# A change to a kernel

A Trainium2 kernel in raw Bass. Each change is traced through the code before it is run; then its result is given, and at the end why.

## The inputs

From the reference program:

~~~python
D_MODEL = 1024
BATCH = 1
SEQ = 512
DEPTH = 1
DEC_BATCH = 1
DEC_SEQ = 32
PAST_LEN = 256
CHUNK = 64
REC_BLOCK = CHUNK // 4
HG_HEADS = 4
HG_DK = 128
HG_DV = 128
GDN_HEADS = 4
GDN_DK = 128
GDN_DV = 128
CONV_W = 4
D_FF = -(-(8 * D_MODEL) // (3 * 256)) * 256
N_MOD = 6
EPS = 1e-6
HG_QK = HG_HEADS * HG_DK
HG_V = HG_HEADS * HG_DV
GDN_QK = GDN_HEADS * GDN_DK
GDN_V = GDN_HEADS * GDN_DV
CONV_CH = 2 * GDN_QK + GDN_V
IN_SIZES = (HG_QK, HG_QK, HG_V, HG_V, GDN_QK, GDN_QK, GDN_V, GDN_HEADS, GDN_HEADS, GDN_V, D_MODEL, D_MODEL)
D_IN = 2 * HG_QK + 2 * HG_V + 2 * GDN_QK + 2 * GDN_V + 2 * GDN_HEADS + 2 * D_MODEL
kernel_name = "hybrid_hgrn2_gdn_streaming_step"
_drawn_inputs = setup_inputs
def setup_inputs(seed: int = 0) -> dict:
    key = jax.random.key(seed)
    ks = jax.random.split(key, 24)
    nrm = lambda k, shape, scale: jax.random.normal(k, shape, jnp.float32) * scale
    dt = jnp.exp(jax.random.uniform(ks[15], (DEPTH, GDN_HEADS), jnp.float32, math.log(1e-3), math.log(1e-1)))
    return {
        "x_prompt": nrm(ks[0], (BATCH, SEQ, D_MODEL), 1.0),
        "x_sample": nrm(ks[1], (DEC_BATCH, DEC_SEQ, D_MODEL), 1.0),
        "state_hgrn": nrm(ks[2], (DEPTH, DEC_BATCH, HG_HEADS, HG_DK, HG_DV), 0.5),
        "state_gdn": nrm(ks[3], (DEPTH, DEC_BATCH, GDN_HEADS, GDN_DK, GDN_DV), 0.1),
        "state_conv": nrm(ks[4], (DEPTH, DEC_BATCH, CONV_W - 1, CONV_CH), 1.0),
        "c_prompt": nrm(ks[5], (BATCH, D_MODEL), 1.0),
        "c_sample": nrm(ks[6], (DEC_BATCH, D_MODEL), 1.0),
        "w_ada": nrm(ks[7], (DEPTH, D_MODEL, N_MOD * D_MODEL), 0.5 * D_MODEL ** -0.5),
        "b_ada": nrm(ks[8], (DEPTH, N_MOD * D_MODEL), 0.02),
        "norm_mix": 1.0 + nrm(ks[9], (DEPTH, D_MODEL), 0.02),
        "w_in": nrm(ks[10], (DEPTH, D_MODEL, D_IN), D_MODEL ** -0.5),
        "hg_lb": nrm(ks[11], (DEPTH, HG_QK), 1.0),
        "hg_norm": 1.0 + nrm(ks[12], (DEPTH, HG_DV), 0.02),
        "conv_w": nrm(ks[13], (DEPTH, CONV_W, CONV_CH), CONV_W ** -0.5),
        "gdn_a_log": jnp.log(jax.random.uniform(ks[14], (DEPTH, GDN_HEADS), jnp.float32, 1.0, 16.0)),
        "gdn_dt_bias": dt + jnp.log(-jnp.expm1(-dt)),
        "gdn_norm": 1.0 + nrm(ks[16], (DEPTH, GDN_DV), 0.02),
        "w_proj_a": nrm(ks[17], (DEPTH, HG_V, D_MODEL), HG_V ** -0.5),
        "w_proj_b": nrm(ks[18], (DEPTH, GDN_V, D_MODEL), GDN_V ** -0.5),
        "w_out": nrm(ks[19], (DEPTH, D_MODEL, D_MODEL), D_MODEL ** -0.5),
        "norm_ffn": 1.0 + nrm(ks[20], (DEPTH, D_MODEL), 0.02),
        "w_up": nrm(ks[21], (DEPTH, D_MODEL, 2 * D_FF), D_MODEL ** -0.5),
        "w_down": nrm(ks[22], (DEPTH, D_FF, D_MODEL), D_FF ** -0.5),
        "final_norm": 1.0 + nrm(ks[23], (D_MODEL,), 0.02),
    }
def setup_inputs(seed=0):
    import zlib
    import numpy as np
    out = dict(_drawn_inputs(seed))
    spreads = {}
    factors = {'state_hgrn': 4.965, 'hg_norm': 8.0, 'gdn_norm': 8.0, 'norm_ffn': 8.0, 'final_norm': 2.903}
    for name, (base, spread) in spreads.items():
        noise = np.random.default_rng([zlib.crc32(name.encode()), seed]).standard_normal(out[name].shape)
        drawn = base * np.exp(spread * noise) if base else spread * noise
        out[name] = jnp.asarray(drawn.astype(out[name].dtype))
    for name, factor in factors.items():
        out[name] = (out[name] * factor).astype(out[name].dtype)
    return out
~~~

## The kernel

This version passes the check below. Parts that the changes do not touch are left out, as marked.

~~~python
from contextlib import ExitStack
import numpy as np
import concourse.bass as bass
from concourse import mybir
F32 = mybir.dt.float32
F32R = mybir.dt.float32r
U32 = mybir.dt.uint32
ALU = mybir.AluOpType
ACT = mybir.ActivationFunctionType
P = 128
D = 1024
KD = D // P
SEQ, DEC = 512, 32
TOK = SEQ + DEC
HALF = TOK // 2
NH = 4
CONV_W = 4
D_FF = 2816
KF = D_FF // P
QUAD = 32
# ... lines 21 to 23 left out
N_CHUNK = SEQ // P
CHUNKS = N_CHUNK + 1
FILLS = [(0, 1), (2, 3), (4,)]
QSCALE = float(P) ** -0.5
EARLY = 4
THIRDS = [range(0, 3), range(3, 6), range(6, KD)]
# ... lines 30 to 45 stand in the diff
BETWEEN = [
    (('g_x', 0, 0), 1), (('g_y', 0, 2), 1), (('g_y', 0, 4), 4), (('g_y', 0, 6), 2), (('g_u', 0, 0), 3),
# ... lines 48 to 67 left out
ROW = TOK + 8
# ... lines 69 to 76 left out
    def __init__(self, w, nk, src, k0, group, first, last, m=P, cols=None):
        self.w, self.nk, self.src, self.k0, self.group = w, nk, src, k0, group
        self.first, self.last, self.m, self.cols = first, last, m, cols or m
def make_plan(t):
    jobs, groups, plan, quicks = [], [], [], []
    def tile(w, c0, m=P):
        return w[:, c0:c0 + m].rearrange("(k p) m -> p k m", p=P)
    def add(kind, arg, parts):
        g = len(groups)
        for n, part in enumerate(parts):
# ... lines 87 to 92 left out
        add(kind, arg, [dict(w=tile(t["w_in"], c0), nk=KD, src="h", k0=0)])
    def do(name, *arg):
        plan.append((name, *arg))
# ... lines 96 to 142 left out
        left = list(parts)
# ... lines 144 to 159 left out
        plan.extend(s for s in steps if s[0] not in ("job", "half"))
# ... lines 161 to 188 left out
    gagb = lambda: add("gagb", 0, [dict(w=t["w_in"][:, 3584:3584 + 2 * NH].rearrange("(k p) m -> p k m", p=P),
                                         nk=KD, src="h", k0=0, m=QUAD + NH, cols=2 * NH)])
# ... lines 191 to 250 left out
    for k, m, inside, after in (("b", EARLY - 1, O_ORDER[0:1], O_ORDER[1:3]), ("a", EARLY, O_ORDER[3:4], O_ORDER[4:6]),
                                ("b", EARLY, O_ORDER[6:7], O_ORDER[7:8])):
# ... lines 253 to 266 left out
    for m in range(KD):
        add("out", m, [dict(w=tile(t["w_out"], m * P), nk=KD, src="y", k0=0)])
    plan.insert(len(plan) - 1, ("split", len(jobs) + 1))
# ... lines 270 to 275 stand in the diff
        for c0 in (0, D_FF):
# ... lines 277 to 285 stand in the diff
            nxt = u + 1 if u < us[-1] else None
            for p in range(len(PRODUCTS)):
# ... lines 288 to 322 left out
            if nxt is not None:
                do("q_hi", nxt, 3)
                do("q_lo", nxt, 3)
# ... lines 326 to 328 left out
        do("q_alo", us[-1])
# ... lines 330 to 352 stand in the diff
        add("down", m, [dict(w=t["w_down"][k0 * P:(k0 + nk) * P, m * P:(m + 1) * P].rearrange("(k p) m -> p k m", p=P),
                             nk=nk, src="a", k0=k0) for k0, nk in ((PART, KD), (PART + KD, KF - PART - KD))])
# ... lines 355 to 360 left out
        plan.extend(s for s in steps if s[0] == "job")
# ... lines 362 to 371 left out
        while plan[at][0] not in stops:
# ... lines 373 to 393 left out
        if plan[n][0] in ("g_norm", "onorm"):
# ... lines 395 to 406 left out
    for before, count in BETWEEN:
        at = next(i for i, x in enumerate(plan) if key(x) == before)
# ... lines 409 to 430 left out
def build(nc, t, outs):
    jobs, groups, plan, quicks = make_plan(t)
# ... lines 433 to 441 left out
    for kind, _, _ in groups:
# ... lines 443 to 445 left out
    split = [i for i in range(len(jobs)) if i not in quick_at]
# ... lines 447 to 451 left out
    ending = len(groups) - 1
# ... lines 453 to 460 left out
    order = [nth(n) for n in range(len(plan))]
# ... lines 462 to 466 left out
    with ctx:
        def sb(name, shape, dt=F32):
            return ctx.enter_context(nc.sbuf_tensor(name, shape, dt))
        def sem(name):
            return ctx.enter_context(nc.semaphore(name))
# ... lines 472 to 479 left out
        mod = sb("mod", [P, 6 * KD, 2])
        gain = sb("gain", [P, 2, KD])
# ... lines 482 to 488 left out
        h_hi = sb("h_hi", [P, KD, ROW], F32R)
        h_lo = sb("h_lo", [P, KD, ROW], F32R)
# ... lines 491 to 495 left out
        val = sb("val", [P, 2, TOK])
        base = (nc.sbuf_base + 31) // 32 * 32
        room = 229344 - base
        where = dict(rec=base, mix=base, ffn=base)
        def at(phase, name, shape, dt=F32, off=None):
            if off is None:
                off = where[phase]
                where[phase] = off + (int(np.prod(shape[1:])) * 4 + 31) // 32 * 32
                assert where[phase] <= base + room, (phase, name, where[phase] - base, room)
            return nc.alloc_sbuf_tensor_at(name, shape, dt, offset=off)
        row, tile = TOK * 4, CHUNKS * 2 * P * 4
        xT = at("rec", "xT", [P, KD, TOK])
# ... lines 508 to 522 left out
        S = at("rec", "S", [P, 3, 2, P])
# ... lines 524 to 580 left out
        where["mix"] += 2 * KD * row
        o_hi = at("mix", "o_hi", [P, 2 * NH, TOK], F32R)
        o_lo = at("mix", "o_lo", [P, 2 * NH, TOK], F32R)
        gate = at("mix", "gate", [P, 2, TOK])
        ya = at("mix", "ya", [P, 2, TOK])
# ... lines 586 to 591 stand in the diff
        x7_lo = at("ffn", "x7_lo", [P, 7, KP, HALF], F32R)
        x7 = at("ffn", "x7", [P, 7, KP, HALF], off=x7_at + 7 * KP * HALF * 4)
        ytok = at("ffn", "ytok", [P, CHUNKS, D], off=x7_at)
        sum_hi = at("ffn", "sum_hi", [P, 4, KP, P], F32R)
        sum_lo = at("ffn", "sum_lo", [P, 4, KP, P], F32R)
# ... lines 597 to 603 left out
        b12 = at("ffn", "b12", [P, KP, HALF], off=near + 2 * 2 * row)
        w_aside["ffn"] = (at("ffn", "up0_hi", [P, KD, P], F32R, off=near + 3 * 2 * row),
                          at("ffn", "up0_lo", [P, KD, P], F32R, off=near + 3 * 2 * row + KD * P * 4))
        ff_shift = at("ffn", "ff_shift", [P, 2, 2, 2])
        g_act = sq
        partial = nc.alloc_sbuf_tensor_at("partial", [P, 4, HALF], F32, offset=rn_at)
        def a_tile(m):
            j = m if m < PART else m - PART
            return a_near[:, j, :, :] if j < 5 else a_far[:, j - 5, :, :]
# ... lines 613 to 616 left out
        src = dict(h=(h_hi, h_lo), o=(o_hi, o_lo), y=(y_hi, y_lo), h2=(h_hi, h_lo))
# ... lines 618 to 628 left out
        G = ctx.enter_context(nc.psum_tensor("G", [P, 2, 2, 512], F32))
# ... lines 630 to 658 left out
        silu_done = sem("silu_done")
        rn_ready = sem("rn_ready")
        rn_used = sem("rn_used")
        val_ready = sem("val_ready")
        hi_ready = sem("hi_ready")
        lo_ready = sem("lo_ready")
# ... lines 665 to 693 left out
        x_scaled = sem("x_scaled")
        x_shifted = sem("x_shifted")
        x_summed = sem("x_summed")
        x7_hi_done = sem("x7_hi_done")
        x7_lo_done = sem("x7_lo_done")
        sum_ready = dict(pool=sem("sum_ready_pool"), dve=sem("sum_ready_dve"))
        q_hi_done = sem("q_hi_done")
        q_lo_done = sem("q_lo_done")
        q_done = sem("q_done")
        q_kept = sem("q_kept")
        q_out = sem("q_out")
# ... lines 705 to 707 left out
        def fill_view(bank, cs, square=True):
# ... lines 709 to 718 left out
        def bc(ap, n):
            return ap.unsqueeze(len(ap.shape)).broadcast_to([*ap.shape, n])
        def mid(ap, n):
            return ap.unsqueeze(1).broadcast_to([ap.shape[0], n, ap.shape[1]])
        def slot_view(g):
            return G[:, g % 2, :, 0:HALF]
        def halves(ap):
            return ap.rearrange("p (n t) -> p n t", n=2)
        def wait_bank(eng, n):
            who, k = freed[n]
            eng.wait_ge(bank_user[who], k)
        def wait_slot(eng, g):
            who, k = slot_freed[g]
            eng.wait_ge(slot_user[who], k)
# ... lines 733 to 738 left out
        GROUPS = [slice(0, SEQ), slice(SEQ, TOK)]
# ... lines 740 to 748 left out
        def spot(*step):
            return plan.index(step)
# ... lines 751 to 767 left out
        groups_at = {(kind, arg): g for g, (kind, arg, _) in enumerate(groups)}
# ... lines 769 to 776 left out
            return pair if name[0] == "g" else 2 + pair
        run_first = {}
        for u, (i, m) in enumerate(quicks):
            run_first[u] = u if not u or quicks[u - 1][0] + 2 != i else run_first[u - 1]
        groups_before = {u: sum(x[0] == "evac" for x in plan[:plan.index(("q_mul", u, 0))]) for u in run_first.values()}
        run_ends = {groups_before[f]: max(u for u in run_first if run_first[u] == f) for f in groups_before}
        def q_bank(u, which):
            first = run_first[u]
            s = groups_before[first] % 2
            if which == "x":
                return G[:, (s + u - first) % 2, 0, 0:HALF]
            return G[:, s if which == "y" else 1 - s, 1, 0:HALF]
# ... lines 789 to 798 stand in the diff
            eng.wait_ge(sum_ready[who], len(own) * u + own.index(what) + 1)
        def sum_of(u, what):
# ... lines 801 to 803 left out
        def a_no(u):
            return 4 * KD + quicks[u][1]
# ... lines 806 to 849 left out
        for i, job in enumerate(jobs):
# ... lines 851 to 935 left out
        def _(act):
            steps = [0]
            pend = []
            seen = dict(conv=0, og=0, val=0)
# ... lines 940 to 948 left out
            def split_weights(i):
# ... lines 950 to 960 left out
                elif nth_ring[i] >= 2:
# ... lines 962 to 972 stand in the diff
                dst = pend.pop()
                act.wait_ge(cy_ready, seen["conv"])
                loaded[0] = "silu"
                act.activation(dst[:, 0:SEQ], cy[:, 0:SEQ], ACT.Silu)
                act.activation(dst[:, SEQ:TOK], cy[:, SMP:SMP + DEC], ACT.Silu).then_inc(conv_ready, 1)
            def rnorm(n, count):
                q, bank = norms[n], first_fill[n]
                dst = rn[:, q % 2, :]
                ln_exp_tables()
                if q >= 2:
                    act.wait_ge(rn_used, q - 1)
                for k, cols_ in enumerate(GROUPS):
                    act.wait_ge(fill_done, bank + k + 1)
                    act.activation(dst[:, cols_], R[:, (bank + k) % 4, 0:cols_.stop - cols_.start], ACT.Ln,
                                   bias=eps[:, 0:1], scale=1.0 / count).then_inc(bank_user["act"], 1)
                wait_bank(act, bank + 1)
                act.activation(dst, dst, ACT.Exp, scale=-0.5).then_inc(rn_ready, 1)
            def read_banks(n, k0, pieces, func=ACT.Copy, scale=1.0):
                for k, (dst, view) in enumerate(pieces):
                    act.wait_ge(fill_done, first_fill[n] + k0 + k + 1)
# ... lines 993 to 1006 left out
            for n, step in enumerate(plan):
                name, a = step[0], step[1:]
# ... lines 1009 to 1028 stand in the diff
                    hi = quick_weights(u, what)[0]
                    if what == "g":
                        wait_weights(act, i)
                        act.wait_ge(job_done, ring[nth_ring[i] - 2] + 1)
                        act.activation(hi, raw[:, i % RAW, :, :], ACT.Copy).then_inc(q_hi_done, 1)
                    elif what == "d":
# ... lines 1035 to 1037 left out
                        act.activation(hi, raw_block(u, 2, 2), ACT.Copy).then_inc(q_hi_done, 1)
                    else:
                        wait_sum(act, u, what)
                        act.activation(hi, w_sum[:, what - 1, :, :], ACT.Copy).then_inc(q_hi_done, 1)
                elif name == "q_read":
                    u, r = a
                    act.wait_ge(q_done, 7 * u + READS[r] + 1)
# ... lines 1045 to 1051 stand in the diff
                    act.wait_ge(q_out, 3 * u + (3, 1)[h])
                    loaded[0] = "silu"
                    x = q_halves(g_act[:, u % 2, :])[h]
                    act.activation(x, x, ACT.Silu).then_inc(q_silu_done, 1)
                elif name == "q_ahi":
                    v = a_no(a[0])
                    act.wait_ge(val_ready, v + 1)
                    act.activation(a_tile(quicks[a[0]][1])[:, 0, :], val[:, v % 2, :], ACT.Copy).then_inc(hi_ready, 1)
# ... lines 1060 to 1104 left out
                elif name == "h1":
                    act.wait_ge(gain_ready, a[0] + 1)
                    for k in (2 * a[0], 2 * a[0] + 1):
                        seen["val"] += 1
                        for g, cols_ in enumerate(GROUPS):
                            ins = act.activation(h_hi[:, k, cols_], xT[:, k, cols_], ACT.Identity,
                                                 bias=mod[:, k, g:g + 1], scale=gain[:, g, k:k + 1])
# ... lines 1112 to 1210 left out
                elif name == "evac":
                    g = a[0]
                    kind, arg, _ = groups[g]
# ... lines 1214 to 1240 left out
                    elif kind in ("hi", "hq"):
                        pair, h = arg
                        wait_group(act, g)
                        dst = inp[:, pair, h, :]
# ... lines 1245 to 1262 left out
                    elif kind == "gate":
                        k, m = (0, 1)[arg[0] == "b"], arg[1]
                        if m == 0:
                            wait_bank(act, last_bank[spot("g_o", 1, 3)])
# ... lines 1267 to 1269 left out
                        elif m > EARLY:
                            wait_slot(act, groups_at[("pa", "pb")[k], m - 1])
                        wait_group(act, g)
                        loaded[0] = "sigmoid"
                        act.activation(halves(gate_row(k, m)), slot_view(g), ACT.Sigmoid)\
                            .then_inc(slot_user["act"], 1)
                    elif kind == "pa":
                        if arg == 0:
# ... lines 1278 to 1284 stand in the diff
                        for grp, cols_ in enumerate(GROUPS):
# ... lines 1286 to 1296 stand in the diff
            later = []
            seen = dict(val=0, conv=0, u=0, s=0)
# ... lines 1299 to 1304 left out
            def split_weights(i):
                job = jobs[i]
                dve.wait_ge(w_hi_done, nth_split[i] + 1)
                if i == gab:
                    hi, lo = weights(i)
                    for q in range(2):
                        at_ = slice(q * QUAD, q * QUAD + NH)
                        ins = dve.tensor_tensor(lo[:, :, at_], raw[:, i % RAW, :, q * NH:(q + 1) * NH],
                                                hi[:, :, at_].bitcast(F32), ALU.subtract)
                    ins.then_inc(w_lo_done, 1)
                    return
                hi, lo = (w[:, 0:job.nk, 0:job.m] for w in weights(i))
                dve.tensor_tensor(lo, raw[:, i % RAW, 0:job.nk, 0:job.m], hi.bitcast(F32),
# ... lines 1318 to 1340 stand in the diff
            def bank(n, k):
                dve.wait_ge(fill_done, first_fill[n] + k + 1)
                return (first_fill[n] + k) % 4
            def copy_packed(n, dst, mask, lv):
# ... lines 1345 to 1366 left out
            for n, step in enumerate(plan):
                name, a = step[0], step[1:]
                if name in ("job", "duo", "split_next"):
                    if a[-1] == out0:
                        low_parts()
                    if follows.get(a[-1]) not in (None, *early) and (name == "split_next" or a[-1] not in woven):
# ... lines 1373 to 1401 stand in the diff
                    u, what = a
                    i = quicks[u][0]
# ... lines 1404 to 1409 left out
                    dve.tensor_tensor(w_sum[:, what - 1, :, :], *sum_of(u, what), ALU.add).then_inc(sum_ready["dve"], 1)
                elif name == "q_lo":
# ... lines 1412 to 1418 stand in the diff
                    dve.tensor_tensor(lo, x, hi.bitcast(F32), ALU.subtract).then_inc(q_lo_done, 1)
                elif name == "q_c12":
                    u = a[0]
                    low_parts()
                    dve.wait_ge(q_done, 7 * u + 4)
                    dve.wait_ge(q_kept, 4 * u + 3)
                    dve.tensor_tensor(q_halves(g_act[:, u % 2, :])[1], q_bank(u, "y"), partial[:, 2, :], ALU.add)\
                        .then_inc(q_out, 1)
                elif name == "q_c22":
                    u = a[0]
                    dve.wait_ge(q_kept, 4 * u + 4)
                    dve.tensor_tensor(q_halves(val[:, a_no(u) % 2, :])[1], partial[:, 3, :], partial[:, 1, :], ALU.add)\
                        .then_inc(q_out, 1)
                elif name == "q_c11":
                    u = a[0]
                    dve.wait_ge(q_done, 7 * u + 6)
                    dve.tensor_tensor(q_halves(g_act[:, u % 2, :])[0], q_bank(u, "z"), partial[:, 0, :], ALU.add)\
                        .then_inc(q_out, 1)
# ... lines 1437 to 1446 left out
                elif name == "q_alo":
                    v = a_no(a[0])
                    hi, lo = (a_tile(quicks[a[0]][1])[:, part, :] for part in range(2))
# ... lines 1450 to 1662 left out
                elif name in ("g_o", "h_o"):
# ... lines 1664 to 1674 left out
                    for h in range(2):
# ... lines 1676 to 1678 left out
                        else:
                            last = (c + 1) * P - 1 if c < N_CHUNK else TOK - 1
# ... lines 1681 to 1724 left out
                elif name == "ogate":
# ... lines 1726 to 1730 left out
                    wait_slot(dve, groups_at["og", hd])
                    dve.tensor_tensor(x, o[:, hd, :], og_row(hd), ALU.mult).then_inc(val_ready, 1)
                    low_parts(1)
                elif name == "last":
                    if a[0] == 0:
                        dve.wait_ge(half_done, 1)
                    else:
                        wait_group(dve, ending)
                    whole, spans = LAST[a[0]]
                    m = KD - 1
                    for grp, span in enumerate(spans):
                        start = span.start - whole.start
                        ins = dve.scalar_tensor_tensor(xT[:, m, span], G[:, ending % 2, a[0], start:start + span.stop - span.start],
                                                       mod[:, 5 * KD + m, grp:grp + 1], xT[:, m, span], ALU.mult, ALU.add)
                    link(ins)
                    span = whole
                    dve.tensor_tensor(sq[:, 0, span], xT[:, m, span], xT[:, m, span], ALU.mult).then_inc(acc_ready, 1)
                    if a[0] == 0:
                        dve.wait_ge(fill_done, last_bank[spot("y_t", m - 2)] + 1)
                    dve.tensor_scalar(val[:, m % 2, span], xT[:, m, span],
                                      vT[:, NA + VB["final"] + m:NA + VB["final"] + m + 1], None,
                                      ALU.mult).then_inc(yT_ready, 1)
                elif name == "tail":
                    dve.wait_ge(tok_rn, a[0] + 1)
                    wait_bank(dve, last_bank[spot("y_t", KD - 2)])
                    for c in TAIL[a[0]][::2]:
                        L = length(c)
                        dve.tensor_scalar(ytok[0:L, c, 0:D - P], ytok[0:L, c, 0:D - P], rn_tok[0:L, 2 * c:2 * c + 1], None,
                                          ALU.mult).then_inc(y_scaled["dve"], 1)
                elif name == "evac":
                    g = a[0]
                    kind, arg, _ = groups[g]
                    s = g % 2
                    done = slot_user["dve"]
                    if kind == "gagb":
                        wait_slot(dve, g)
                        dve.wait_ge(sp_log, 1)
                        dve.tensor_scalar(vec4[:, 3:4], vec4[:, 2:3], -1.0, None, ALU.mult)
                        ga = acc[0:NH, :]
                        dve.tensor_scalar(rows[:, 0, :], ga, vec4[:, 0:1], 0.0, ALU.add, ALU.max)
                        link(dve.tensor_scalar(rows[:, 1, :], ga, vec4[:, 0:1], None, ALU.add))
                        dve.scalar_tensor_tensor(rows[:, 1, :], rows[:, 0, :], -2.0, rows[:, 1, :], ALU.mult,
                                                 ALU.add).then_inc(x_rows, 1)
                    elif kind in ("pa", "pb"):
                        wait_group(dve, g)
                        k = 0 if kind == "pa" else 1
                        wait_slot(dve, groups_at["gate", ("ab"[k], arg)])
# ... lines 1778 to 1782 left out
                        if kind == "pa":
                            x = new_val(y_hi[:, arg, :], y_lo[:, arg, :])
                            dve.tensor_tensor(x, ya[:, 0, :], ya[:, 1, :], ALU.add).then_inc(val_ready, 1)
                    elif g != ending and kind in ("out", "down", "down_a"):
# ... lines 1787 to 1790 left out
                        for grp, half, inside, cols_ in PIECES:
                            ins = dve.scalar_tensor_tensor(xT[:, arg, cols_], G[:, s, half, inside],
                                                           mod[:, v * KD + arg, grp:grp + 1], xT[:, arg, cols_],
                                                           ALU.mult, ALU.add)
# ... lines 1795 to 1801 stand in the diff
                            ins.then_inc(val_ready, 1)
                        if kind != "down_a":
                            add_square(arg, 1 if kind == "out" else 2)
                        if kind == "out" and arg == KD - 1:
                            low_parts()
                        if kind == "down":
                            if arg >= 2:
                                dve.wait_ge(fill_done, last_bank[spot("y_t", arg - 2)] + 1)
# ... lines 1810 to 1812 left out
                    elif kind == "ffg":
                        if arg == 0:
                            mean_rn = rnorm(spot("sums"))
                        wait_group(dve, g)
                        dve.tensor_tensor(halves(g_act[:, arg % 2, :]), slot_view(g), halves(mean_rn), ALU.mult)
# ... lines 1818 to 1832 stand in the diff
            def fill(n, k, products):
# ... lines 1834 to 1839 left out
            def products(*parts, ks=None):
                for k in range(jobs[parts[0][0]].nk) if ks is None else ks:
                    for i, half in parts:
                        job = jobs[i]
                        cols_ = slice(HALF, TOK + 2 if job.src == "h2" else TOK) if half else slice(0, HALF)
                        if job.group == ending:
                            cols_ = LAST[half][0]
                        out = G[0:job.m, job.group % 2, half, 0:cols_.stop - cols_.start]
                        at = job.k0 + k
                        need = vals_before[job.src] + (O_ORDER.index(at) if job.src == "o" else at) + 1
                        if need > seen["lo"]:
                            pe.wait_ge(lo_ready, need)
                            seen["lo"] = need
                        wh, wl = (w[:, k, 0:job.m] for w in weights(i))
                        xh, xl = moving(job, k, cols_)
# ... lines 1855 to 1875 left out
            def wait_lv(pair, lv):
                wait_bank(pe, last_bank[spot("g_y", pair, lv)])
            pe.wait_ge(ident_in, 16)
            for n, step in enumerate(plan):
                name, a = step[0], step[1:]
                if name == "job":
                    i = a[0]
                    job = jobs[i]
                    g = job.group
                    if job.first and g >= 2:
                        wait_slot(pe, g - 2)
                        if g in run_ends:
                            pe.wait_ge(q_out, 3 * run_ends[g] + 1)
                        elif g - 1 in run_ends:
                            pe.wait_ge(val_ready, a_no(run_ends[g - 1]) + 1)
                    pe.wait_ge(w_lo_done, nth_split[i] + 1)
                    products((i, 0), ks=range(KD - 1) if i == out0 else THIRDS[0] if i in woven else None)
                elif name == "half":
                    if a[0] == out0:
                        products((a[0], 1), ks=range(KD - 1))
                        products((a[0], 0), (a[0], 1), ks=(KD - 1,))
                    else:
                        products((a[0], 1), ks=THIRDS[0] if a[0] in woven else None)
                elif name == "more":
                    products((a[0], a[1]), ks=THIRDS[a[2]])
                elif name == "q_mul":
                    u, p = a
                    first = run_first[u]
                    what, b = PRODUCTS[p]
                    bank = "xyxyxzx"[p]
                    if p == 0:
                        if u < first + 2:
                            wait_slot(pe, groups_before[first] - 2 + u - first)
                        else:
                            pe.wait_ge(val_ready, a_no(u - 2) + 1)
                    elif p == 1 and u > first:
                        pe.wait_ge(q_out, 3 * (u - 1) + 1)
                    elif p == 5:
                        if u == first:
                            wait_slot(pe, groups_before[first] - 1)
                        else:
# ... lines 1917 to 1925 stand in the diff
                    out = q_bank(u, bank)
                    for k in range(KP):
                        wh, wl = hi[:, k, :], lo[:, k, :]
# ... lines 1929 to 1940 left out
                elif name == "first_chunks":
                    wait_slot(pe, jobs[a[0]].group - 2)
# ... lines 1943 to 2169 left out
    low = np.stack([m[0:QUAD, 0:QUAD].T for m in levels[:LAST_SMALL + 1]], 1)
    low = np.tile(low, (P // QUAD, 1, 1)).astype(np.float32)
# ... lines 2172 to 2177 left out
    row = lambda *names: np.concatenate([x[n].reshape(-1, P) for n in names])
# ... lines 2179 to 2208 left out
~~~

## The check

Each version is built for the chip and then run in the instruction-level simulator with its race detector on. The run must end, and the outputs must be finite and agree with the reference within bounds. A version can fail by a data race, a semaphore race, a deadlock, NaN or inf, wrong values, a read of memory that it has not written, or a refusal by the build. The simulator fills memory that was never written with NaN and refuses most reads of bytes that still belong to an earlier tile.

## Change 1, to the kernel above

~~~diff
--- before.py
+++ after.py
@@ -30,16 +30,22 @@
 PACK = 2 * N_CHUNK
 LAST_SMALL = 4
 STAGES = 4
-PLAIN = 4
+PLAIN = 5
 PART = 10
 KP = KD // 2
 SUM_BY = {1: "pool", 2: "dve", 4: "dve", 3: "pool"}
 SUM_ORDER = (1, 2, 4, 3)
-PRODUCTS = (("g", 0), (1, 1), (2, 2), (4, 3), (3, 4), ("g", 5), ("d", 6))
 SUM_USED = {1: 2, 2: 3, 4: 4, 3: 5}
 READS = (0, 1, 2, 4)
 PREPARED = ("g", 1, 2, 4, 3, "d")
-B11, NT1, NT2, B22, T3, B21, T4 = range(7)
+FIRST_HI = (1, 2, "g", 4, 3, "d")
+FIRST_LO = (1, "g", 2, 4, 3, "d")
+T4, B11, NT1, NT2, B22, T3, B21 = range(7)
+B12 = 7
+NORMED = (B11, B12, B22, B21)
+SUMMED = (NT1, NT2, T3, T4)
+ROUNDED = (B11, NT1, B22, NT2, T3, B21, T4)
+PRODUCTS = (("g", B11), (1, NT1), (2, NT2), (4, B22), (3, T3), ("g", B21), ("d", T4))
 SUMS_AT = 4
 ADA_TILES = 4 * KD
 HK = D // 2
@@ -270,6 +276,7 @@
     def up(m):
         add("ffg", m, [dict(w=tile(t["w_up"], m * P), nk=KD, src="h2", k0=0)])
         add("ffu", m, [dict(w=tile(t["w_up"], D_FF + m * P), nk=KD, src="h2", k0=0)])
+        do("up_mul", m)
     def quick(m):
         u = len(quicks)
         quicks.append((len(jobs), m))
@@ -277,9 +284,9 @@
             jobs.append(Job(tile(t["w_up"], c0 + m * P), KD, "x7", 0, None, True, True))
         return u
     def prepare(u):
-        return [("q_add", u, 1), ("q_add", u, 2), ("q_hi", u, "g"), ("q_hi", u, 1), ("q_lo", u, "g"), ("q_hi", u, 2),
-                ("q_lo", u, 1), ("q_add", u, 4), ("q_hi", u, 4), ("q_lo", u, 2), ("q_add", u, 3), ("q_lo", u, 4),
-                ("q_hi", u, 3), ("q_lo", u, 3), ("q_hi", u, "d"), ("q_lo", u, "d")]
+        return [("q_add", u, 1), ("q_add", u, 2), ("q_hi", u, 1), ("q_lo", u, 1), ("q_hi", u, 2), ("q_add", u, 4)], \
+               [("q_hi", u, "g"), ("q_lo", u, "g"), ("q_lo", u, 2), ("q_hi", u, 4), ("q_add", u, 3)], \
+               [("q_lo", u, 4), ("q_hi", u, 3), ("q_lo", u, 3), ("q_hi", u, "d"), ("q_lo", u, "d")]
     def quick_run(ms):
         us = [quick(m) for m in ms]
         for u in us:
@@ -330,23 +337,39 @@
     def behind_step(step, *steps):
         at = plan.index(step) + 1
         plan[at:at] = steps
+    u0 = len(jobs)
     for n in range(2):
-        do("first_chunks", len(jobs) + n)
+        do("first_chunks", u0 + n)
+    do("split", u0 + 2)
     do("sums")
-    u0 = len(jobs)
+    for b in NORMED[:3]:
+        do("x_norm", b)
+    do("x_shift", B11)
     duo(lambda: up(0))
     for m in range(1, PLAIN):
         up(m)
-    behind_step(("duo", u0, u0 + 1), *[("x_norm", k) for k in (0, 2, 4, 6, 1, 3, 5, 7)])
-    behind_step(("half", u0 + 2), *[("x_sum", j) for j in (NT1, NT2, T3, T4)])
-    for i, blocks in ((3, (B11, NT1)), (4, (NT2,)), (5, (B22, T3)), (6, (B21, T4))):
-        behind_step(("half", u0 + i), *[(x, b) for b in blocks for x in ("x_hi", "x_lo")])
-    behind_step(("half", u0 + 7), *prepare(0))
+    first, last = u0 + 2, u0 + 2 * PLAIN - 1
+    later_mul = ("up_mul", 0)
+    plan.remove(later_mul)
+    behind_step(("duo", u0, u0 + 1), ("split_hi", first + 1))
+    behind_step(("half", first), ("split_lo", first + 1), ("x_norm", B21), ("x_shift", B12), later_mul)
+    behind_step(("half", first + 1), ("x_sum", NT1), ("x_hi", B11), ("x_shift", B22), ("x_lo", B11))
+    behind_step(("half", first + 2), ("x_sum", NT2), ("x_shift", B21), ("x_hi", NT1))
+    behind_step(("half", first + 3), ("x_sum", T3), ("x_lo", NT1), ("x_hi", B22), ("x_sum", T4), ("x_hi", NT2))
+    behind_step(("half", first + 4), ("x_lo", B22), ("x_hi", T3))
+    behind_step(("half", first + 5), ("x_lo", NT2), ("x_hi", B21), ("x_lo", T3))
+    behind_step(("half", first + 6), ("x_hi", T4), ("x_lo", B21))
+    sums, high, low = prepare(0)
+    behind_step(("half", last), ("x_lo", T4), *sums, *high)
+    plan.extend(low)
     quick_run(range(PLAIN, PART))
     for m in range(KD):
         add("down_a", m, [dict(w=t["w_down"][k0 * P:(k0 + nk) * P, m * P:(m + 1) * P].rearrange("(k p) m -> p k m", p=P),
-                               nk=nk, src="a", k0=k0) for k0, nk in ((0, PART - KD), (PART - KD, KD))])
-    behind_step(("half", len(jobs) - 2), *prepare(len(quicks)))
+                               nk=nk, src="a", k0=k0) for k0, nk in ((0, PART // 2), (PART // 2, PART // 2))])
+    sums, high, low = prepare(len(quicks))
+    behind_step(("half", len(jobs) - 2), *sums)
+    behind_step(("half", len(jobs) - 1), *high)
+    plan.extend(low)
     quick_run(range(PART, KF))
     for m in range(KD):
         mark = len(plan)
@@ -586,6 +609,7 @@
         assert where["mix"] == base + 36 * row
         y_hi = at("mix", "y_hi", [P, KD, TOK], F32R)
         y_lo = at("mix", "y_lo", [P, KD, TOK], F32R, off=base + KD * row)
+        xg = at("ffn", "xg", [P, KD, TOK], off=base + 2 * KD * row)
         where["ffn"] += KD * row
         x7_at = where["ffn"]
         x7_hi = at("ffn", "x7_hi", [P, 7, KP, HALF], F32R)
@@ -789,10 +813,8 @@
         def raw_block(u, i, j):
             at_ = (quicks[u][0] + i - 1) % RAW
             return raw[:, at_, j - 1:KD:2, :]
-        def x_places(k):
-            if k % 2:
-                return x7[:, B21, k // 2, :], x7[:, B22, k // 2, :]
-            return x7[:, B11, k // 2, :], b12[:, k // 2, :]
+        def x_block(b):
+            return b12[:, :, :] if b == B12 else x7[:, b, :, :]
         def wait_sum(eng, u, what):
             who = SUM_BY[what]
             own = [s for s in SUM_ORDER if SUM_BY[s] == who]
@@ -962,11 +984,11 @@
                     act.wait_ge(job_done, ring[nth_ring[i] - 2] + 1)
                 act.activation(weights(i)[0][:, 0:job.nk, 0:job.m], raw[:, i % RAW, 0:job.nk, 0:job.m],
                                ACT.Copy).then_inc(w_hi_done, 1)
-            def split_val(dst):
+            def split_val(dst, src=None):
                 v = seen["val"]
                 seen["val"] += 1
                 act.wait_ge(val_ready, v + 1)
-                act.activation(dst, val[:, v % 2, :], ACT.Copy).then_inc(hi_ready, 1)
+                act.activation(dst, val[:, v % 2, :] if src is None else src, ACT.Copy).then_inc(hi_ready, 1)
             def conv_silu():
                 if not pend:
                     return
@@ -1009,20 +1031,27 @@
                 if name in ("job", "duo", "split_next"):
                     if follows.get(a[-1]) not in (None, *early) and (name == "split_next" or a[-1] not in woven):
                         split_weights(follows[a[-1]])
-                elif name == "x_norm":
-                    k = a[0]
-                    act.wait_ge(x_scaled, order[n] + 1)
-                    left, right = x_places(k)
-                    for dst, g in ((left, 0), (right[:, 0:SEQ - HALF], 0), (right[:, SEQ - HALF:HALF], 1)):
-                        ins = act.activation(dst, dst, ACT.Identity, bias=mod[:, 3 * KD + k, g:g + 1])
+                elif name == "x_shift":
+                    b = a[0]
+                    act.wait_ge(x_scaled, NORMED.index(b) + 1)
+                    x = x_block(b)
+                    for j in range(KP):
+                        k = 2 * j + (b in (B21, B22))
+                        for g, cols_ in ((0, slice(0, SEQ - HALF)), (1, slice(SEQ - HALF, HALF))) \
+                                if b in (B12, B22) else ((0, slice(0, HALF)),):
+                            ins = act.activation(x[:, j, cols_], x[:, j, cols_], ACT.Identity, bias=mod[:, 3 * KD + k, g:g + 1])
                     ins.then_inc(x_shifted, 1)
                 elif name == "x_hi":
                     b = a[0]
-                    if b in (NT1, NT2, T3, T4):
-                        act.wait_ge(x_summed, (NT1, NT2, T3, T4).index(b) + 1)
+                    if b in SUMMED:
+                        act.wait_ge(x_summed, SUMMED.index(b) + 1)
                     else:
-                        act.wait_ge(x_shifted, KD)
+                        act.wait_ge(x_shifted, NORMED.index(b) + 1)
+                    if b not in (T4, B11, NT1, NT2):
+                        act.wait_ge(x_scaled, len(NORMED))
                     act.activation(x7_hi[:, b, :, :], x7[:, b, :, :], ACT.Copy).then_inc(x7_hi_done, 1)
+                elif name == "up_mul":
+                    split_val(a_tile(a[0])[:, 0, :])
                 elif name == "q_hi":
                     u, what = a
                     i = quicks[u][0]
@@ -1045,7 +1074,7 @@
                     if u:
                         act.wait_ge(q_out, 3 * (u - 1) + (3, 2, 1, 2)[r])
                     else:
-                        act.wait_ge(val_ready, a_no(0))
+                        wait_slot(act, groups_before[0] - 1)
                     act.activation(partial[:, r, :], q_bank(u, "y" if r == 1 else "x"), ACT.Copy).then_inc(q_kept, 1)
                 elif name == "q_silu":
                     u, h = a
@@ -1278,7 +1307,7 @@
                             act.wait_ge(state_out, 32 * len(units))
                         split_val(y_hi[:, arg, :])
                     elif kind == "out":
-                        split_val(h_hi[:, arg, 0:TOK])
+                        split_val(h_hi[:, arg, 0:TOK], xg[:, arg, :])
                     elif kind == "ffg":
                         wait_slot(act, g)
                         loaded[0] = "silu"
@@ -1286,11 +1315,6 @@
                             x = g_act[:, arg % 2, cols_]
                             ins = act.activation(x, x, ACT.Silu, bias=ff_shift[:, 0, arg % 2, grp:grp + 1])
                         ins.then_inc(silu_done, 1)
-                    elif kind == "ffu":
-                        v = seen["val"]
-                        seen["val"] += 1
-                        act.wait_ge(val_ready, v + 1)
-                        act.activation(a_tile(arg)[:, 0, :], val[:, v % 2, :], ACT.Copy).then_inc(hi_ready, 1)
         @block.vector
         def _(dve):
             steps = [0]
@@ -1318,23 +1342,23 @@
                                   ALU.subtract).then_inc(w_lo_done, 1)
             def low_parts(keep=0):
                 while len(later) > keep:
-                    v, hi, lo, shift = later.pop(0)
+                    v, hi, lo, shift, x = later.pop(0)
                     dve.wait_ge(hi_ready, v + 1)
                     if shift is None:
-                        ins = dve.tensor_tensor(lo, val[:, v % 2, :], hi.bitcast(F32), ALU.subtract)
+                        ins = dve.tensor_tensor(lo, x, hi.bitcast(F32), ALU.subtract)
                     else:
                         for g, cols_ in enumerate(GROUPS):
                             ins = dve.scalar_tensor_tensor(lo[:, cols_], val[:, v % 2, cols_], shift[:, g:g + 1],
                                                            hi[:, cols_].bitcast(F32), ALU.add, ALU.subtract)
                     ins.then_inc(lo_ready, 1)
-            def new_val(hi, lo, shift=None):
+            def new_val(hi, lo, shift=None, x=None):
                 v = seen["val"]
                 seen["val"] += 1
                 low_parts(1)
                 if v >= 2:
                     dve.wait_ge(lo_ready, v - 1)
-                later.append((v, hi, lo, shift))
-                return val[:, v % 2, :]
+                later.append((v, hi, lo, shift, val[:, v % 2, :] if x is None else x))
+                return later[-1][-1]
             def rnorm(n):
                 dve.wait_ge(rn_ready, norms[n] + 1)
                 return rn[:, norms[n] % 2, :]
@@ -1373,29 +1397,23 @@
                         split_weights(follows[a[-1]])
                     low_parts()
                 elif name == "x_norm":
-                    k = a[0]
-                    mean_rn = rnorm(spot("sums"))
-                    left, right = x_places(k)
-                    for dst, g, cols_ in ((left, 0, slice(0, HALF)), (right[:, 0:SEQ - HALF], 0, slice(HALF, SEQ)),
-                                          (right[:, SEQ - HALF:HALF], 1, slice(SEQ, TOK))):
-                        ins = dve.scalar_tensor_tensor(dst, xT[:, k, cols_], gain[:, g, k:k + 1], mean_rn[:, cols_],
-                                                       ALU.mult, ALU.mult)
-                    ins.then_inc(x_scaled, 1)
+                    b = a[0]
+                    cols_ = slice(HALF, TOK) if b in (B12, B22) else slice(0, HALF)
+                    dve.tensor_tensor(x_block(b), xg[:, int(b in (B21, B22)):KD:2, cols_],
+                                      mid(rnorm(spot("sums"))[:, cols_], KP), ALU.mult).then_inc(x_scaled, 1)
                 elif name == "x_sum":
                     j = a[0]
-                    dve.wait_ge(x_shifted, KP if j == NT1 else KD)
-                    if j == NT1:
-                        ins = dve.tensor_tensor(x7[:, j, :, :], x7[:, B11, :, :], b12[:, :, :], ALU.subtract)
-                    elif j == T3:
-                        ins = dve.tensor_tensor(x7[:, j, :, :], x7[:, B22, :, :], b12[:, :, :], ALU.subtract)
+                    dve.wait_ge(x_shifted, (2, 3, 3, 4)[SUMMED.index(j)])
+                    if j in (NT1, T3):
+                        ins = dve.tensor_tensor(x_block(j), x_block(B11 if j == NT1 else B22), x_block(B12), ALU.subtract)
                     else:
                         dve.wait_ge(x_summed, 1 if j == NT2 else 2)
-                        ins = dve.scalar_tensor_tensor(x7[:, j, :, :], x7[:, NT1 if j == NT2 else NT2, :, :], -1.0,
-                                                       x7[:, B22 if j == NT2 else B21, :, :], ALU.mult, ALU.subtract)
+                        ins = dve.scalar_tensor_tensor(x_block(j), x_block(NT1 if j == NT2 else NT2), -1.0,
+                                                       x_block(B22 if j == NT2 else B21), ALU.mult, ALU.subtract)
                     ins.then_inc(x_summed, 1)
                 elif name == "x_lo":
                     b = a[0]
-                    dve.wait_ge(x7_hi_done, b + 1)
+                    dve.wait_ge(x7_hi_done, ROUNDED.index(b) + 1)
                     dve.tensor_tensor(x7_lo[:, b, :, :], x7[:, b, :, :], x7_hi[:, b, :, :].bitcast(F32), ALU.subtract)\
                         .then_inc(x7_lo_done, 1)
                 elif name == "q_add" and SUM_BY[a[1]] == "dve":
@@ -1412,7 +1430,7 @@
                     u, what = a
                     i = quicks[u][0]
                     hi, lo = quick_weights(u, what)
-                    dve.wait_ge(q_hi_done, 6 * u + PREPARED.index(what) + 1)
+                    dve.wait_ge(q_hi_done, 6 * u + (FIRST_HI if run_first[u] == u else PREPARED).index(what) + 1)
                     if what in (1, 2):
                         wait_sum(dve, u, 2 * what)
                     x = raw[:, i % RAW, :, :] if what == "g" else raw_block(u, 2, 2) if what == "d" else w_sum[:, what - 1, :, :]
@@ -1795,7 +1813,7 @@
                         ins.then_inc(done, 1)
                         wait_slot(dve, g)
                         if kind == "out":
-                            x = new_val(h_hi[:, arg, 0:TOK], h_lo[:, arg, 0:TOK])
+                            x = new_val(h_hi[:, arg, 0:TOK], h_lo[:, arg, 0:TOK], x=xg[:, arg, :])
                             for grp, cols_ in enumerate(GROUPS):
                                 ins = dve.tensor_scalar(x[:, cols_], xT[:, arg, cols_], gain[:, grp, arg:arg + 1], None,
                                                         ALU.mult)
@@ -1818,15 +1836,23 @@
                         dve.tensor_copy(ff_shift[:, 0, arg % 2, :], G[:, s, 1, HALF:HALF + 2]).then_inc(done, 1)
                     elif kind == "ffu":
                         wait_group(dve, g)
-                        x = new_val(*(a_tile(arg)[:, part, :] for part in range(2)))
-                        dve.tensor_tensor(halves(x), slot_view(g), halves(mean_rn), ALU.mult)
+                        v = seen["val"]
+                        seen["val"] += 1
+                        low_parts()
+                        dve.wait_ge(lo_ready, v - 1)
+                        dve.tensor_tensor(halves(val[:, v % 2, :]), slot_view(g), halves(mean_rn), ALU.mult)
                         dve.tensor_copy(ff_shift[:, 1, arg % 2, :], G[:, s, 1, HALF:HALF + 2]).then_inc(done, 1)
-                        wait_slot(dve, g)
-                        dve.wait_ge(silu_done, arg + 1)
-                        for grp, cols_ in enumerate(GROUPS):
-                            ins = dve.scalar_tensor_tensor(x[:, cols_], x[:, cols_], ff_shift[:, 1, arg % 2, grp:grp + 1],
-                                                           g_act[:, arg % 2, cols_], ALU.add, ALU.mult)
-                        ins.then_inc(val_ready, 1)
+                elif name == "up_mul":
+                    m = a[0]
+                    v = seen["val"] - 1
+                    x = val[:, v % 2, :]
+                    wait_slot(dve, groups_at["ffu", m])
+                    dve.wait_ge(silu_done, m + 1)
+                    for grp, cols_ in enumerate(GROUPS):
+                        ins = dve.scalar_tensor_tensor(x[:, cols_], x[:, cols_], ff_shift[:, 1, m % 2, grp:grp + 1],
+                                                       g_act[:, m % 2, cols_], ALU.add, ALU.mult)
+                    ins.then_inc(val_ready, 1)
+                    later.append((v, *(a_tile(m)[:, part, :] for part in range(2)), None, x))
         @block.tensor
         def _(pe):
             seen = dict(s=0, lo=0)
@@ -1917,9 +1943,9 @@
                             pe.wait_ge(q_out, 3 * u)
                     if p in (2, 3, 4, 6):
                         pe.wait_ge(q_kept, 4 * u + {2: 1, 3: 2, 4: 3, 6: 4}[p])
-                    pe.wait_ge(q_lo_done, 6 * u + PREPARED.index(what) + 1)
+                    pe.wait_ge(q_lo_done, 6 * u + (FIRST_LO if first == u else PREPARED).index(what) + 1)
                     if u == 0:
-                        pe.wait_ge(x7_lo_done, b + 1)
+                        pe.wait_ge(x7_lo_done, ROUNDED.index(b) + 1)
                     hi, lo = quick_weights(u, what)
                     if what == "g":
                         hi, lo = (w[:, p // 5:KD:2, :] for w in (hi, lo))
~~~

### Trace

1. Hunks in order.
 - Constants: `PLAIN` 4 to 5; x7 blocks renumbered T4=0, B11=1, NT1=2, NT2=3, B22=4, T3=5, B21=6, B12=7; order tuples `NORMED`, `SUMMED`, `ROUNDED`, `FIRST_HI`, `FIRST_LO`.
 - `up` gains an `up_mul` step; `prepare` returns three lists.
 - Plan: early `split` of u0+2, x steps spread behind halves, `down_a` K cut 5+5.
 - Memory: new `xg` at base+16 rows.
 - ACT: `split_val` source, `x_shift`, `x_hi` waits, `up_mul`, the `q_read` wait, `ffu` evac branch removed.
 - DVE: `later` carries x; `x_norm`, `x_sum`, `x_lo`, `q_lo` counts; `ffu` evac split from `up_mul`.
 - PE: `q_lo_done` and `x7_lo_done` indices.

2. `xg` placement. A row is 544*4 = 2176 B. `xT` is rows 0-8, `y_lo` 8-16, `o_hi` 16-24, `o_lo` 24-32, `gate` and `ya` 32-36, `y_hi` 36-44. So `xg` lies exactly on `o_hi`. Is `o_hi` still read when out 0 writes `xg`? The `out` evac runs after its group's matmuls, which follow all pa/pb matmuls; by the Trainium skill's TensorE page, MATMULs complete in program order. The pa products needed `lo_ready` for every o tile, so the DVE low parts of o are done as well. Closed.

3. `xg` against x7. One block is 4*272*4 = 4352 B, 2 rows. `x7_hi` block b is rows 8+2b, and `x7`/`x7_lo` share rows 22+2b. `xg` (16-24) therefore meets `x7_hi` blocks 4, 5, 6 and `x7` block 0.
 - `x_hi` for blocks 4, 5, 6 takes `act.wait_ge(x_scaled, len(NORMED))`; the exempt blocks (0-3) sit on rows 8-16.
 - `x7` block 0 is T4, written by `x_sum` after `x_shifted` 4, which follows `x_scaled` 4.
 - The h2 low parts reading `xg` are drained by `low_parts()` at out `KD - 1`, each after `hi_ready`, so ACT has read too.
 Norms write blocks 1, 4, 6 and b12, outside `xg`. `y_lo` under `x7_hi` 0-3 is dead, because the norm depends on all out evacuations.

4. Counts of the x chain. `x_norm` order is B11, B12, B22, then B21 behind half `first`. `x_shift` order is B11, B12, B22, B21. Both equal `NORMED`. `x_sum` order is NT1, NT2, T3, T4 with `x_shifted` 2, 3, 3, 4: NT1 = B11-B12 needs 2; NT2 = -NT1-B22 needs 3; T3 = B22-B12 needs 3; T4 = -NT2-B21 needs 4. The `x_summed` waits of 1 and 2 match. `x_hi` runs B11, NT1, B22, NT2, T3, B21, T4, equal to `ROUNDED`; `x_lo` runs the same.

5. In-place `x_lo` destroys `x7[b]`. Does any sum read a destroyed block? B11 goes after NT1's sum; NT1 at first+3 after NT2's sum at first+2; B22 at first+4 after T3's and NT2's sums; NT2 at first+5 and B21 at first+6 after T4's sum at first+3. No. Last index: first = u0+2, last = u0+9 = first+7, and five plain ups make ten jobs, so every `half` exists.

6. Data equality. Old even k went left to B11, right to b12; odd k left to B21, right to B22. `xg[:, int(b in (B21, B22)):KD:2, cols_]` gives four tiles of 272 columns, `mid` gives [P, 4, 272]; shapes agree. In the right-hand blocks the shift splits at 240, as before. The product xT*gain*rn plus mod 3*KD is unchanged. Operands are SBUF fp32, legal for both engines.

7. b12 and near tiles. `a_near` starts on a line left out; if it starts at `near`, b12 (near+4 rows) is tile 2. The last b12 read is T3's sum behind half u0+5, the ffu 2 job. Tile 2 is written after `up_mul` 2, later on DVE; ACT waits `val_ready` from there. Tile 4 may touch the up0 weights, used only by job u0+1, long finished.

8. `up_mul` and val. ffu m takes v = 32+m. At v = 33 the evac calls `low_parts()` and waits `lo_ready` 32, covering value 31 and below; slot 1 is free. For v = 34, `lo_ready` 33 covers value 32 in the same slot. `up_mul` 0 sits behind half u0+2: DVE waits `silu_done` 1, given by ACT in the duo's ffg evac, so no cycle. It appends to `later`; the next `job` step drains it after ACT's `up_mul` 0 raised `hi_ready`. The removed ACT `ffu` branch is exactly replaced by `split_val`, in the same order. Does ffg 2 overwrite `g_act` slot 0 early? `up_mul` 0 precedes it on DVE, and the `low_parts()` of a `job` step between them waits the `hi_ready` that ACT raises after `up_mul` 0's `val_ready`. With m = 4 and quick u = 0 both on `g_act` slot 0, `up_mul` 4 has waited `silu_done` 5, and `q_c12` follows it on DVE, where its own `low_parts()` first waits the `hi_ready` that ACT raises after `up_mul` 4's `val_ready`.

9. `q_read` of u = 0 now waits `wait_slot(act, groups_before[0] - 1)` instead of `val_ready`. `partial` covers rn. The last rn reader is the multiply in the ffu 4 evac; the freeing increment is on the `ff_shift` copy behind it. VectorE is strict FIFO, and the skill says the next op does not start until the pipe empties, so the multiply has ended. Removing `val_ready` exposes nothing else in `partial`. The group count before the run grew by 2, so bank parity holds.

10. Preparation. First-of-run `q_hi` order is 1, 2, g, 4, 3, d; `q_lo` is 1, g, 2, 4, 3, d; both match the tuples used by DVE and PE. DVE's `q_lo` 1 follows sum 2, and `q_lo` 2 follows sum 4. ACT's g wait is on an older ring job that PE can finish without these steps. Does anything else index `q_hi_done` or `q_lo_done` through `PREPARED`, such as the raw-slot release? Those lines are left out, as are ACT's waits for "d".

11. Splits. `split` u0+2, `split_hi` and `split_lo` u0+3 rest on handlers and on `early`, left out. By plan order, u0+2 precedes the duo and u0+3 follows it, so ring reuse after job u0 can be met. The early `x_shift` B11 needs ACT's norm at `sums`; that handler is left out, and plan order puts it first.

12. `down_a` parts (0,5) and (5,5) cover k 0-9, the ten tiles below `PART`. `a_no(0)` = 37 uses val slot 1, whose value 35 was drained by the ffu 4 evac.

13. Weighing. No printed line gives a failure; the counts and aliases agree at every place traced. The riskiest new access is `xg` over `x7_hi` blocks 4-6, closed by `act.wait_ge(x_scaled, len(NORMED))`. Remaining doubt is a race or stall in the omitted release and split lines. The forecast is a pass.

Verdict before the run: it passes the check (chance of passing: 77 in 100).

### Result

The version failed with a data race.

~~~text
PsumBankConflict: PSUM bank conflict (core 0): DVE READ(G) and the earlier PE WRITE(G) both use PSUM bank 2, partitions 0-31, and nothing orders them: the earlier instruction is PE instruction #5729 and engine DVE is only synchronized with PE instructions through #5725.
Prior Instruction I-11453 :  PE Matmult wait:S[lo_ready]>=34 out=[dt.float32@G_set+1024:[[2048, 128], [1, 272]]] in=[dt.float32r@a_near_117_set+1088:[[5440, 128], [1, 272]], dt.float32r@w_hi_set+128:[[2048, 128], [1, 128]]] start_tensor_calc=False stop_tensor_calc=False tile_size=(128, 128) tile_position=(0, 0) 
Current Instruction I-4394 : DVE TensorScalarPtr wait:S[q_done]>=35 out=[dt.float32@val_set+544:[[1088, 128], [1, 272]]] in=[dt.float32@G_set+1024:[[2048, 128], [1, 272]], -1, dt.float32@sq_set:[[1088, 128], [1, 272]]] op0=AluOpType.mult reverse0=False op1=AluOpType.mult reverse1=False apply_transpose=False is_tensor_scalar_addr=False is_scalar_tensor_tensor=True is_tensor_tensor_scan=False negate_second_output=False  update:S[val_ready]++1
~~~

## Trying a fix

DVE reads `G` at 1024, slot 1, half 0, bank 2, under `q_done` 35 = 7*4+7: the closing read of bank "x" of quick unit u = 4. The unordered PE write is k = 1 of the first `down_a` job: `a_near` at 1088, `lo_ready` 34. `PLAIN = 5` makes `quick_run(range(PLAIN, PART))` five units instead of six. `q_bank` puts "x" in slot (s + u - first) % 2, so the last "x" moves from slot 1 - s to slot s, the slot of group g, the first after the run. For that group PE waits only `q_out` 3*4+1, which `q_c12` raises after reading "y". The wait for `val_ready` stands with group g + 1. A repair can give group g that wait when the run is odd. Doing it at the job's slot wait keeps `PLAIN` and `PART`; the second run has twelve units and needs nothing.

~~~diff
--- before.py
+++ after.py
@@ -1913,4 +1913,6 @@
                         if g in run_ends:
                             pe.wait_ge(q_out, 3 * run_ends[g] + 1)
+                            if (run_ends[g] - run_first[run_ends[g]]) % 2 == 0:
+                                pe.wait_ge(val_ready, a_no(run_ends[g]) + 1)
                         elif g - 1 in run_ends:
                             pe.wait_ge(val_ready, a_no(run_ends[g - 1]) + 1)
~~~

The new wait asks `val_ready` for a_no(4) + 1 = 42, which the DVE instruction of the message itself raises, so its read precedes the first `down_a` matmul. Group g + 1 still waits for the same count, covering "z". A deadlock would need that DVE step to depend on this job; plan order likely puts it earlier, since `q_alo` closes the run. Doubt remains over left-out release lines and the second run's preparation. Chance of passing: 82 in 100.

The patched version passed the check.

The run confirms that the added `val_ready` wait removes this conflict and that the check ends without deadlock; the patched version was not run on a chip. The patch cures the fault: the wait counts the very DVE read that must come first, and it is asked only after an odd run. Given up is the overlap of group g's first products with the end of u = 4. `PLAIN = 5` and the rest of the change stay. The check reports no other fault in the patched version.

"PE waits only `q_out` 3*4+1" holds for that branch alone: `wait_slot(pe, g - 2)`, `w_lo_done` and `lo_ready` are waited for too, and none covers the read. That the DVE step comes earlier in plan order was a guess at left-out lines, and said so with "likely".

## Why change 1 failed

The rule is in the message and in the Trainium skill's PSUM page: PE and VectorE on one bank and quadrant need ordering. Before the change the six-member run left its last x bank in the slot of the second group after the run, and `elif g - 1 in run_ends` guarded it there with `val_ready`. On a chip (not run) this is harmful, since the unread sums can be overwritten or the access can collide.

The trace in hindsight. Step 9 went wrong: "The group count before the run grew by 2, so bank parity holds." It checked only where the run starts. It assumed without checking that the run's length stayed even.

Step 12 reached `down_a` but checked only the K split, `a_no(0)` and the val slots, never the PSUM bank of the first group. Step 13 was then wrong that "No printed line gives a failure", and wrong to leave the remaining doubt to omitted lines: `q_bank`, `run_ends`, `products` and the `job` waits are all printed.

Step 9 also leaned on the pipe emptying between DVE operations. The Trainium skill's VectorE page calls that gap no data-visibility fence and says an instruction that is not held starts earlier. That support was weak, though no run reports a fault there, in the patched version either.

To carry over. When a change alters how many items rotate through two PSUM banks, compute the bank of the last item and of the next user. Then check that the next user's wait covers that bank's last reader, for odd counts as well as even.
